# A change to a kernel

A Trainium2 kernel in Tile. Each change is traced through the code before it is run; then its result is given, and at the end why.

## The inputs

From the reference program:

~~~python
D_MODEL = 1024
BATCH = 1
SEQ = 1024
DEPTH = 1
MEM_LEN = 256
N_MLSTM_HEADS = 4
MLSTM_HEAD_DIM = 128
MLSTM_WIDTH = N_MLSTM_HEADS * MLSTM_HEAD_DIM
CONV_WIDTH = 4
MLSTM_CHUNK = 128
N_DIFF_HEADS = 4
DIFF_QK_DIM = 64
DIFF_V_DIM = 2 * DIFF_QK_DIM
DIFF_WIDTH = N_DIFF_HEADS * DIFF_V_DIM
Q_BLOCK = 128
N_MEM_HEADS = 4
MEM_HEAD_DIM = 128
MEM_WIDTH = N_MEM_HEADS * MEM_HEAD_DIM
MIX_WIDTH = MLSTM_WIDTH + DIFF_WIDTH + MEM_WIDTH
IN_WIDTHS = (MLSTM_WIDTH, MLSTM_WIDTH, MLSTM_WIDTH,
             2 * N_DIFF_HEADS * DIFF_QK_DIM, 2 * N_DIFF_HEADS * DIFF_QK_DIM, DIFF_WIDTH, DIFF_WIDTH,
             MEM_WIDTH, MEM_WIDTH)
IN_WIDTH = 4608
NORM_EPS = 1e-6
kernel_name = 'hybrid_mlstm_diffattn_memxattn'
_first_inputs = setup_inputs
_narrow_inputs = setup_inputs
~~~

The reference program's inputs, by name, type and shape:

~~~text
x: float32 [1, 1024, 1024]
mem: float32 [1, 256, 1024]
norm_g: float32 [1, 1024]
w_in: float32 [1, 1024, 4608]
conv_w: float32 [1, 4, 512]
conv_b: float32 [1, 512]
wq_m: float32 [1, 4, 128, 128]
wk_m: float32 [1, 4, 128, 128]
wv_m: float32 [1, 4, 128, 128]
w_if: float32 [1, 1536, 8]
b_if: float32 [1, 8]
mnorm_g: float32 [1, 512]
skip_m: float32 [1, 512]
lam_q1: float32 [1, 64]
lam_k1: float32 [1, 64]
lam_q2: float32 [1, 64]
lam_k2: float32 [1, 64]
dnorm_g: float32 [1, 512]
mem_norm_g: float32 [1, 1024]
w_mem_kv: float32 [1, 1024, 1024]
w_out: float32 [1, 1536, 1024]
final_g: float32 [1024]
~~~

## The kernel

This version passes the check below. Parts that the changes do not touch are left out, as marked.

~~~python
from contextlib import ExitStack
import concourse.bass as bass
import concourse.tile as tile
from concourse import mybir
from concourse.masks import make_identity
from concourse._compat import with_exitstack
F32 = mybir.dt.float32
F32R = mybir.dt.float32r
BF16 = mybir.dt.bfloat16
AF = mybir.ActivationFunctionType
ALU = mybir.AluOpType
AX = mybir.AxisListType
P = 128
S = 1024
D = 1024
NB = 8
H = 4
EPS = 1e-6
NEG = -1.0e30
LAM_INIT = 0.2
CS = float(P) ** -0.5
POOL_LO = ("wkm0", "wkm1")
BUFS = {"h": 16, "w": 8, "g": 5, "qk": 14, "vd": 4, "p": 4, "pT": 2}
WIDE = ("qk",)
C_XM, C_OM, C_ZM, C_QD, C_KD, C_VD, C_ZD, C_QC, C_ZC = [512 * i for i in range(9)]
@with_exitstack
def hybrid_layer(ctx: ExitStack, tc: tile.TileContext, x, mem, norm_g, w_in, conv_w, conv_b, wq_m, wk_m,
                 wv_m, w_if, b_if, mnorm_g, skip_m, lam_q1, lam_k1, lam_q2, lam_k2, dnorm_g, mem_norm_g,
                 w_mem_kv, w_out, final_g, out):
    nc = tc.nc
    act, dve, pool, pe = nc.scalar, nc.vector, nc.gpsimd, nc.tensor
    load = nc.sync.dma_start
    store = nc.sync.dma_start
    x, mem, w_in, w_mem_kv, w_out, out = x[0], mem[0], w_in[0], w_mem_kv[0], w_out[0], out[0]
    cst = ctx.enter_context(tc.tile_pool(name="cst", bufs=1))
    sm = ctx.enter_context(tc.tile_pool(name="sm", bufs=3))
    ps = ctx.enter_context(tc.tile_pool(name="ps", bufs=2, space=bass.MemoryType.PSUM))
    dr = ctx.enter_context(tc.tile_pool(name="dr", bufs=1, space=bass.MemoryType.DRAM))
    big = ctx.enter_context(tc.tile_pool(name="big", bufs=1))
    def slot(tag, name, dt=F32, n=1024):
        tile_ = big.tile([P, max(n, 1032) if tag in WIDE else n], dt, tag=tag, bufs=BUFS[tag], name=name)
        return tile_[:, :n] if tag in WIDE else tile_
    def half(name):
        return slot("g", name, n=512)
    def pj(name):
        return ps.tile([P, 512], F32, tag="pj", name=name)
    def po(name):
        return ps.tile([P, 512], F32, tag="o", name=name)
    def pbig(name):
        return ps.tile([P, 1024], F32, tag="s", name=name)
    act.preload_act_table_set("natural_log_exp_and_others")
    ident = cst.tile([P, P], F32, name="ident")
    make_identity(nc, ident)
    identb = cst.tile([P, P], BF16, name="identb")
    dve.tensor_copy(out=identb, in_=ident)
    maskb = cst.tile([P, P], BF16, name="maskb")
    dve.memset(maskb, 0.0)
    pool.affine_select(out=maskb, in_=maskb, pattern=[[-1, P]], compare_op=ALU.is_ge, fill=NEG, base=0,
                       channel_multiplier=1)
    mhalf = cst.tile([P, 8], F32, name="mhalf")
    dve.memset(mhalf, -0.5)
    def rsqrt_mean(dst, ssq, n, width, tag):
        t = sm.tile([P, 8], F32, tag="rs", name=f"rs_{tag}")
        dve.tensor_scalar(out=t[:, :width], in0=ssq, scalar1=1.0 / n, scalar2=EPS, op0=ALU.mult, op1=ALU.add)
        pool.tensor_tensor(out=dst, in0=t[:, :width], in1=mhalf[:, :width], op=ALU.pow)
    def split(dst_hi, dst_lo, src):
        act.activation(dst_hi, src, AF.Copy)
        dve.tensor_tensor(out=dst_lo, in0=src, in1=dst_hi.bitcast(F32), op=ALU.subtract)
    def split_w(hi, lo, raw, lo_eng=None):
        pool.tensor_scalar(out=hi, in0=raw, scalar1=1.0, scalar2=0.0, op0=ALU.mult, op1=ALU.add)
        (lo_eng or dve).tensor_tensor(out=lo, in0=raw, in1=hi.bitcast(F32), op=ALU.subtract)
    def sigmoid(dst, src, tmp):
        act.activation(tmp, src, AF.Exp, scale=-1.0)
        act.activation(tmp, tmp, AF.Ln, bias=1.0)
        act.activation(dst, tmp, AF.Exp, scale=-1.0)
    stream, raws = [], {}
    def plan_w(src, c0, tag, wide=False, wtag="w", rtag="w"):
        v = src.rearrange("(k p) c -> p k c", p=P)
        for g in range(2 if wide else 1):
            ap = v[:, 4 * g:4 * g + 4, c0:c0 + 256] if wide else v[:, :, c0:c0 + P]
            stream.append((f"{tag}{g}" if wide else tag, ap, 4 if wide else 8, wtag, rtag))
    for h in range(H):
        plan_w(w_mem_kv, h * P, f"wkm{h}")
    for cg in range(2):
        plan_w(w_mem_kv, 512 + 256 * cg, f"wvm{cg}", True, "qk")
    for h in range(H):
        plan_w(w_in, C_QC + h * P, f"wqc{h}")
        plan_w(w_in, C_ZC + h * P, f"wzc{h}")
    for h in range(H):
        plan_w(w_in, C_XM + h * P, f"wxm{h}")
    for cg in range(2):
        plan_w(w_in, C_OM + 256 * cg, f"wom{cg}", True)
    for h in range(H):
        plan_w(w_in, C_ZM + h * P, f"wzm{h}")
    for cg in range(2):
        plan_w(w_in, C_VD + 256 * cg, f"wvd{cg}", True)
    for n_, h in (("q", 0), ("k", 0), ("q", 1), ("k", 1), ("z", 0), ("q", 2), ("k", 2), ("z", 1), ("q", 3), ("k", 3), ("z", 2),
                  ("z", 3)):
        plan_w(w_in, {"q": C_QD, "k": C_KD, "z": C_ZD}[n_] + h * P, f"w{n_}d{h}")
    def fetch_w(n):
        while len(raws) < min(n, len(stream)):
            tag, ap, kk, _, rtag = stream[len(raws)]
            raw = raws[tag] = slot(rtag, f"{tag}r")
            load(out=raw.rearrange("p (k c) -> p k c", k=kk), in_=ap)
    def load_w(tag):
        i = [e[0] for e in stream].index(tag)
        fetch_w(i + 1 + {"wzc0": 1, "wqc1": 1, "wzc1": 0}.get(tag, 2))
        kk, wtag = stream[i][2:4]
        hi, lo = [slot(wtag, f"{tag}{part}", F32R) for part in range(2)]
        split_w(hi, lo, raws[tag], pool if tag in POOL_LO else None)
        return [v.rearrange("p (k c) -> p k c", k=kk) for v in (hi, lo)]
    def load_w256(tag):
        return [load_w(f"{tag}{g}") for g in range(2)]
    def hT_ap(t, k, part, c0, n):
        return hT[t, k // 2, part][:, k % 2, c0:c0 + n]
    def proj_T_steps(w, t, tag):
        acc = pj(tag)
        n = 0
        for k in range(8):
            for wp, hp in ((0, 0), (0, 1), (1, 0)):
                pe.matmul(acc, lhsT=w[wp][:, k, :], rhs=hT_ap(t, k, hp, 0, 512), start=n == 0, stop=n == 23)
                n += 1
                yield
        return acc
    def run(steps):
        while True:
            try:
                next(steps)
            except StopIteration as e:
                return e.value
    def proj_T(w, t, tag):
        return run(proj_T_steps(w, t, tag))
    def proj_N(w2, b, tag):
        acc = pj(tag)[:, :256]
        n = 0
        for k in range(8):
            for hp, wp in ((0, 0), (0, 1), (1, 0)):
                pe.matmul(acc, lhsT=hT_ap(b // 4, k, hp, (b % 4) * P, P), rhs=w2[k // 4][wp][:, k % 4, :],
                          start=n == 0, stop=n == 23)
                n += 1
        return acc
    Y = dr.tile([NB, P, 12, P], F32, name="Yd")
    def store_y(kt, t, ap):
        store(out=Y[4 * t:4 * t + 4, :, kt, :].rearrange("b p s -> p b s"),
              in_=ap.rearrange("p (b s) -> p b s", b=4))
    def norm_transpose(src, blocks, g_, tag, sink):
        gbc, gsrc = g_
        for b in blocks:
            xt = slot("p", f"{tag}x{b}")
            load(out=xt, in_=src[b * P:(b + 1) * P, :])
            if b == 0 and gsrc is not None:
                load(out=gbc, in_=gsrc[0].partition_broadcast(P))
            xn = slot("pT", f"{tag}n{b}")
            ssq = sm.tile([P, 1], F32, tag="ssq", name=f"{tag}ssq{b}")
            act.activation(xn, xt, AF.Square, accum_out=ssq)
            rstd = sm.tile([P, 1], F32, tag="rstd", name=f"{tag}rstd{b}")
            rsqrt_mean(rstd, ssq, D, 1, f"{tag}{b}")
            dve.scalar_tensor_tensor(out=xn, in0=xt, scalar=rstd, in1=gbc, op0=ALU.mult, op1=ALU.mult)
            pt = pbig(f"{tag}pt{b}")
            for k in range(8):
                pe.transpose(out=pt[:, k * P:(k + 1) * P], in_=xn[:, k * P:(k + 1) * P], identity=ident)
            for k0, kk, dhi, dlo in sink(b):
                split(dhi, dlo, pt[:, k0 * P:(k0 + kk) * P].rearrange("p (k t) -> p k t", k=kk))
    mT = [[slot("vd", f"mT{g}{part}", F32R).rearrange("p (k m) -> p k m", k=4) for part in range(2)]
          for g in range(2)]
    hT = {}
    for t in range(2):
        for kp in range(4):
            for part in range(2):
                hT[t, kp, part] = slot("h", f"hT{t}{kp}{part}", F32R).rearrange("p (k t) -> p k t", k=2)
    def m_sink(b):
        return [[4 * g, 4] + [mT[g][part][:, :, b * P:(b + 1) * P] for part in range(2)] for g in range(2)]
    def x_sink(b):
        c = slice((b % 4) * P, (b % 4 + 1) * P)
        return [[2 * kp, 2] + [hT[b // 4, kp, part][:, :, c] for part in range(2)] for kp in range(4)]
    mgbc = slot("qk", "mgbc")
    gbc = slot("qk", "gbc")
    norm_transpose(mem, range(2), (mgbc, mem_norm_g), "m", m_sink)
    kmh = slot("qk", "kmh", F32R).rearrange("p (h m) -> p h m", h=H)
    kml = slot("qk", "kml", F32R).rearrange("p (h m) -> p h m", h=H)
    vm = slot("qk", "vm").rearrange("p (b c) -> p b c", b=2)
    def km_head(h):
        w = load_w(f"wkm{h}")
        acc = pj(f"km{h}")[:, :256]
        n = 0
        for k in range(8):
            for wp, mp_ in ((0, 0), (0, 1), (1, 0)):
                pe.matmul(acc, lhsT=w[wp][:, k, :], rhs=mT[k // 4][mp_][:, k % 4, :], start=n == 0, stop=n == 23)
                n += 1
        split(kmh[:, h, :], kml[:, h, :], acc)
    def vm_cols(cg):
        w2 = load_w256(f"wvm{cg}")
        for b in range(2):
            acc = pj(f"vm{cg}{b}")[:, :256]
            n = 0
            for k in range(8):
                for mp_, wp in ((0, 0), (0, 1), (1, 0)):
                    pe.matmul(acc, lhsT=mT[k // 4][mp_][:, k % 4, b * P:(b + 1) * P],
                              rhs=w2[k // 4][wp][:, k % 4, :], start=n == 0, stop=n == 23)
                    n += 1
            act.activation(vm[:, b, cg * 256:(cg + 1) * 256], acc, AF.Copy)
    wcomb = cst.tile([P, 64], F32, name="wcomb")
    wqk = []
    def gate_weights():
        wif = half("wif")[:, :96].rearrange("p (g c) -> p g c", g=12)
        load(out=wif, in_=w_if[0].rearrange("(g p) c -> p g c", p=P))
        wsrc, wt = slot("p", "wsrc"), slot("pT", "wt")
        pc = po("wcp")
        both = slot("qk", "wqk", F32R)
        wqk.extend(both[:, i * 512:i * 512 + 512].rearrange("p (h e) -> p h e", h=H) for i in range(2))
        for g, src in enumerate((wq_m, wk_m, wv_m)):
            half_ = slice((g % 2) * 512, (g % 2) * 512 + 512)
            raw, wT = wsrc[:, half_], wt[:, half_]
            load(out=raw.rearrange("p (h e) -> p h e", h=H), in_=src[0].rearrange("h d e -> d h e"))
            pt = po(f"wtp{g}")
            for h in range(H):
                pe.transpose(out=pt[:, h * P:(h + 1) * P], in_=raw[:, h * P:(h + 1) * P], identity=ident)
            act.activation(wT, pt, AF.Copy)
            if g == 1:
                for h in range(H):
                    for i in range(2):
                        pe.matmul(pc[:, h * 8:h * 8 + 8], lhsT=wt[:, i * 512 + h * P:i * 512 + (h + 1) * P],
                                  rhs=wif[:, 4 * i + h, :], start=i == 0, stop=i == 1)
                pq = po("wqkp")
                for h in range(H):
                    pe.matmul(pq[:, h * P:(h + 1) * P], lhsT=wt[:, h * P:(h + 1) * P],
                              rhs=wt[:, 512 + h * P:512 + (h + 1) * P], start=True, stop=True)
                act.activation(raw, pq, AF.Copy, scale=CS)
                split(both[:, :512], both[:, 512:], raw)
        for h in range(H):
            pe.matmul(pc[:, 32 + h * 8:40 + h * 8], lhsT=wt[:, h * P:(h + 1) * P], rhs=wif[:, 8 + h, :], start=True,
                      stop=True)
        dve.tensor_copy(out=wcomb, in_=pc[:, :64])
    qc, szc = {}, {}
    wc_ = {}
    def cross_weights(h):
        qc[h] = slot("qk", f"qch{h}", F32R), slot("qk", f"qcl{h}", F32R)
        szc[h] = slot("qk", f"szc{h}", n=1032)[:, :1024]
        wc_[h] = load_w(f"wqc{h}"), load_w(f"wzc{h}")
    def cross_proj(h, t):
        (qh, ql), sz = qc[h], szc[h]
        c = slice(t * 512, t * 512 + 512)
        split(qh[:, c], ql[:, c], proj_T(wc_[h][0], t, f"qc{h}{t}"))
        acc = proj_T(wc_[h][1], t, f"zc{h}{t}")
        sigmoid(sz[:, c], acc, sz[:, c])
        dve.tensor_tensor(out=sz[:, c], in0=acc, in1=sz[:, c], op=ALU.mult)
    def cross_core(h, t):
        (qh, ql), sz = qc[h], szc[h]
        sc = pbig(f"sc{h}{t}").rearrange("p (b m) -> p b m", b=4)
        for b in range(4):
            tok = slice((4 * t + b) * P, (4 * t + b + 1) * P)
            for n, (a_, b_) in enumerate(((qh, kmh), (qh, kml), (ql, kmh))):
                pe.matmul(sc[:, b, :], lhsT=a_[:, tok], rhs=b_[:, h, :], start=n == 0, stop=n == 2)
        nb = sm.tile([P, 4], F32, tag="cnb", name=f"cnb{h}{t}")
        dve.tensor_reduce(out=nb, in_=sc, op=ALU.max, axis=AX.X)
        dve.tensor_scalar(out=nb, in0=nb, scalar1=-CS, scalar2=None, op0=ALU.mult)
        pr = slot("p", f"cp{h}{t}").rearrange("p (b m) -> p b m", b=4)
        sums = sm.tile([P, 4], F32, tag="csum", name=f"csum{h}{t}")
        for b in range(4):
            act.activation(pr[:, b, :], sc[:, b, :], AF.Exp, scale=CS, bias=nb[:, b:b + 1],
                           accum_out=sums[:, b:b + 1])
        dve.reciprocal(out=sums, in_=sums)
        for b in range(4):
            pool.tensor_scalar(out=pr[:, b, :], in0=pr[:, b, :], scalar1=sums[:, b:b + 1], scalar2=0.0,
                               op0=ALU.mult, op1=ALU.add)
        pT = [slot(t_, f"cpT{t_}{h}{t}", F32R).rearrange("p (m s) -> p m s", m=2) for t_ in ("p", "pT")]
        for m in range(2):
            pt = po(f"cpt{h}{t}{m}")
            for b in range(4):
                pe.transpose(out=pt[:, b * P:(b + 1) * P], in_=pr[:, b, m * P:(m + 1) * P], identity=ident)
            split(pT[0][:, m, :], pT[1][:, m, :], pt)
        acc = po(f"oc{h}{t}")
        for m in range(2):
            for n, (a_, b_) in enumerate(((vmh, 0), (vml, 0), (vmh, 1))):
                pe.matmul(acc, lhsT=a_[:, m, h * P:(h + 1) * P], rhs=pT[b_][:, m, :], start=m == 0 and n == 0,
                          stop=m == 1 and n == 2)
        c = slice(t * 512, t * 512 + 512)
        dve.tensor_tensor(out=sz[:, c], in0=acc, in1=sz[:, c], op=ALU.mult)
        store_y(4 + h, t, sz[:, c])
    def x_block(b):
        norm_transpose(x, (b,), (gbc, norm_g if b == 0 else None), "x", x_sink)
    km_head(0)
    km_head(1)
    x_block(0)
    km_head(2)
    x_block(1)
    km_head(3)
    x_block(2)
    vm_cols(0)
    x_block(3)
    vm_cols(1)
    cross_weights(0)
    x_block(4)
    cross_proj(0, 0)
    x_block(5)
    cross_weights(1)
    x_block(6)
    cross_proj(1, 0)
    x_block(7)
    vmh = slot("qk", "vmh", F32R).rearrange("p (b c) -> p b c", b=2)
    vml = slot("qk", "vml", F32R).rearrange("p (b c) -> p b c", b=2)
    split_w(vmh, vml, vm, pool)
    mn = cst.tile([P, H], F32, name="mn")
    sk = cst.tile([P, H], F32, name="sk")
    cb = cst.tile([P, H], F32, name="cb")
    cw = cst.tile([P, 4, H], F32, name="cw")
    bif = cst.tile([P, 8], F32, name="bif")
    load(out=mn, in_=mnorm_g[0].rearrange("(h p) -> p h", p=P))
    load(out=sk, in_=skip_m[0].rearrange("(h p) -> p h", p=P))
    load(out=cb, in_=conv_b[0].rearrange("(h p) -> p h", p=P))
    for k in range(4):
        load(out=cw[:, k, :], in_=conv_w[0][k].rearrange("(h p) -> p h", p=P))
    load(out=bif, in_=b_if[0].partition_broadcast(P))
    dnc = cst.tile([P, H], F32, name="dnc")
    load(out=dnc, in_=dnorm_g[0].rearrange("(h p) -> p h", p=P))
    dve.tensor_scalar(out=dnc, in0=dnc, scalar1=1.0 - LAM_INIT, scalar2=None, op0=ALU.mult)
    lamt = slot("p", "lamt")
    lamv = lamt[:, :256].rearrange("p (i e) -> p i e", i=4)
    for i, v in enumerate((lam_q1, lam_k1, lam_q2, lam_k2)):
        load(out=lamv[:, i, :], in_=v[0].partition_broadcast(P))
    nlam = cst.tile([P, 1], F32, name="nlam")
    lt = lamt[:, 256:384].rearrange("p (i e) -> p i e", i=2)
    ls = cst.tile([P, 2], F32, name="ls")
    for i in range(2):
        dve.tensor_tensor(out=lt[:, i, :], in0=lamv[:, 2 * i, :], in1=lamv[:, 2 * i + 1, :], op=ALU.mult)
    dve.tensor_reduce(out=ls, in_=lt, op=ALU.add, axis=AX.X)
    act.activation(ls, ls, AF.Exp)
    dve.tensor_tensor(out=nlam, in0=ls[:, 1:2], in1=ls[:, 0:1], op=ALU.subtract)
    dve.tensor_scalar(out=nlam, in0=nlam, scalar1=LAM_INIT, scalar2=None, op0=ALU.subtract)
    gate_weights()
    cross_proj(0, 1)
    cross_proj(1, 1)
    for h in range(H):
        if h > 1:
            cross_weights(h)
            for t in range(2):
                cross_proj(h, t)
        for t in range(2):
            cross_core(h, t)
    lo64, hi64 = slice(0, 64), slice(64, 128)
    QA, KA, KB, od_, ssq_, zg = {}, {}, {}, {}, {}, {}
    wd_ = {}
    def diff_w(tag):
        if tag not in wd_:
            wd_[tag] = load_w(tag)
        return wd_[tag]
    DW = ["wqd0", "wkd0", "wqd1", "wkd1", "wzd0", "wqd2", "wkd2", "wzd1", "wqd3", "wkd3", "wzd2", "wzd3"]
    def diff_w2(tag):
        w = diff_w(tag)
        i = DW.index(tag) + 1
        if i < len(DW):
            diff_w(DW[i])
        return w
    def proj_steps(h):
        w = diff_w2(f"wqd{h}")
        q = QA[h] = [slot("qk", f"QA{h}{m}", F32R) for m in range(2)]
        for t in range(2):
            c = slice(t * 512, t * 512 + 512)
            acc = yield from proj_T_steps(w, t, f"qd{h}{t}")
            for m, src, oth in ((0, lo64, hi64), (1, hi64, lo64)):
                act.activation(q[m][src, c], acc[src], AF.Copy, scale=0.125)
                dve.scalar_tensor_tensor(out=q[m][oth, c], in0=acc[src], scalar=0.125, in1=q[m][src, c].bitcast(F32),
                                         op0=ALU.mult, op1=ALU.subtract)
        w = diff_w2(f"wkd{h}")
        ka = KA[h] = [slot("qk", f"KA{h}{m}", F32R) for m in range(2)]
        kb = KB[h] = [slot("qk", f"KB{h}{m}", F32R) for m in range(2)]
        for t in range(2):
            c = slice(t * 512, t * 512 + 512)
            acc = yield from proj_T_steps(w, t, f"kd{h}{t}")
            for m, src, oth in ((0, lo64, hi64), (1, hi64, lo64)):
                for dst in (src, oth):
                    act.activation(ka[m][dst, c], acc[src], AF.Copy)
                for dst in (src, oth):
                    dve.tensor_tensor(out=kb[m][dst, c], in0=acc[src], in1=ka[m][src, c].bitcast(F32),
                                      op=ALU.subtract)
    def z_steps(h):
        w = diff_w2(f"wzd{h}")
        for t in (1, 0):
            acc = yield from proj_T_steps(w, t, f"zd{h}{t}")
            sg = zg[h, t] = half(f"szd{h}{t}")
            sigmoid(sg, acc, sg)
            dve.scalar_tensor_tensor(out=sg, in0=acc, scalar=dnc[:, h:h + 1], in1=sg, op0=ALU.mult, op1=ALU.mult)
    bk = {}
    def scores(h, j, m):
        if h not in od_:
            od_[h] = slot("qk", f"od{h}", n=1032)[:, :1024].rearrange("p (b c) -> p b c", b=NB)
            ssq_[h] = sm.tile([P, NB], F32, tag="dssq", name=f"dssq{h}")
        n = (j + 1) * P
        if m == 0:
            bk[h, j] = [sm.tile([P, 2], F32, tag=tg, name=f"{tg}{h}{j}") for tg in ("dnb", "dsum")] + [[]]
        nb, sums, pp = bk[h, j][:3]
        sc = pbig(f"ds{h}{j}{m}")
        lhs = QA[h][m][:, j * P:(j + 1) * P]
        for c0 in range(0, n, 512):
            w_ = min(512, n - c0)
            last = c0 + w_ == n
            pe.matmul(sc[:, c0:c0 + w_], lhsT=lhs, rhs=KA[h][m][:, c0:c0 + w_], start=True, stop=False)
            pe.matmul(sc[:, c0:c0 + w_], lhsT=lhs, rhs=KB[h][m][:, c0:c0 + w_], start=False, stop=not last)
            if last:
                pe.matmul(sc[:, n - P:n], lhsT=identb, rhs=maskb, start=False, stop=True)
        dve.tensor_reduce(out=nb[:, m:m + 1], in_=sc[:, :n], op=ALU.max, axis=AX.X, negate=True)
        p_ = slot("p", f"dp{h}{j}{m}")
        act.activation(p_[:, :n], sc[:, :n], AF.Exp, bias=nb[:, m:m + 1], accum_out=sums[:, m:m + 1])
        pp.append(p_)
        if m:
            rec = sm.tile([P, 3], F32, tag="drec", name=f"drec{h}{j}")
            bk[h, j].append(rec)
            dve.reciprocal(out=rec[:, :2], in_=sums)
            dve.scalar_tensor_tensor(out=rec[:, 2:3], in0=rec[:, 1:2], scalar=nlam, in1=sums[:, 0:1], op0=ALU.mult,
# ... lines 410 to 412 left out
    def turn(h, j):
        pp = bk[h, j][2]
        pT = slot("pT", f"dpT{h}{j}")
        bk[h, j].append(pT)
        for g in range(0, j + 1, 4):
            cnt = min(4, j + 1 - g)
            pt = po(f"dpt{h}{j}{g}")
            for i in range(cnt):
                pe.transpose(out=pt[:, i * P:(i + 1) * P], in_=pp[0][:, (g + i) * P:(g + i + 1) * P], identity=ident)
            if g:
                dve.tensor_copy(out=pT[:, g * P:(g + cnt) * P], in_=pt[:, :cnt * P])
            else:
                act.activation(pT[:, g * P:(g + cnt) * P], pt[:, :cnt * P], AF.Copy)
    def values(h, j):
        rec, pT = bk[h, j][3:]
        od, ssq = od_[h], ssq_[h]
        acc = po(f"dov{h}{j}")[:, :P]
        for i in range(j + 1):
            pe.matmul(acc, lhsT=pT[:, i * P:(i + 1) * P], rhs=vd[h][:, i, :], start=i == 0, stop=i == j)
        dve.tensor_scalar(out=od[:, j, :], in0=acc, scalar1=rec[:, 0:1], scalar2=None, op0=ALU.mult)
        sq = sm.tile([P, P], F32, tag="dsq", name=f"dsq{h}{j}", bufs=2)
        act.activation(sq, acc, AF.Square, scale=rec[:, 0:1], accum_out=ssq[:, j:j + 1])
    def diff_norm(h, ts):
        od = od_[h]
        b0, b1 = 4 * ts[0], 4 * ts[-1] + 4
        rstd = sm.tile([P, NB], F32, tag="drstd", name=f"drstd{h}{b0}")
        rsqrt_mean(rstd[:, b0:b1], ssq_[h][:, b0:b1], P, b1 - b0, f"d{h}{b0}")
        for j in range(b0, b1):
            pool.tensor_scalar(out=od[:, j, :], in0=od[:, j, :], scalar1=rstd[:, j:j + 1], scalar2=0.0,
                               op0=ALU.mult, op1=ALU.add)
    def diff_out(h, ts):
        for t in ts:
            sg = zg[h, t]
            pt = po(f"dot{h}{t}")
            for i in range(4):
                pe.transpose(out=pt[:, i * P:(i + 1) * P], in_=od_[h][:, 4 * t + i, :], identity=ident)
            dve.tensor_tensor(out=sg, in0=pt, in1=sg, op=ALU.mult)
            store_y(8 + h, t, sg)
    def vd_block(cg, b, w2):
        acc = proj_N(w2, b, f"vd{cg}{b}")
        act.activation(vd[2 * cg][:, b, :], acc[:, :P], AF.Copy)
        dve.tensor_copy(out=vd[2 * cg + 1][:, b, :], in_=acc[:, P:])
    SOd = [dr.tile([P, 512], F32, name=f"SOd{b}") for b in range(NB)]
    def om_cols(cg):
        w2 = load_w256(f"wom{cg}")
        for b in range(NB):
            acc = proj_N(w2, b, f"om{cg}{b}")
            so = half(f"so{cg}{b}")[:, :256]
            sigmoid(so, acc, so)
            store(out=SOd[b][:, cg * 256:(cg + 1) * 256], in_=so)
    xm, xcv = [], []
    for h in range(H):
        xm.append(slot("qk" if h < 3 else "vd", f"xm{h}"))
        xcv.append(slot("qk" if h < 3 else "vd", f"xcv{h}"))
    wkm, wvm = slot("qk", "wkm"), slot("qk", "wvm")
    wkc = wkm[:, :544].rearrange("p (h e) -> p h e", h=H)
    wvc = wvm[:, :544].rearrange("p (h e) -> p h e", h=H)
    SG = half("SG").rearrange("p (b k c) -> p b k c", b=NB, k=8)
    def mlstm_weights():
        pool.tensor_scalar(out=wkc[:, :, :P], in0=ident.unsqueeze(1).broadcast_to([P, H, P]), scalar1=1.0, scalar2=0.0,
                           op0=ALU.mult, op1=ALU.add)
        load(out=wvc[:, :, :P], in_=wv_m[0].rearrange("h d e -> d h e"))
        for i, dst in enumerate((wkc, wvc)):
            pool.tensor_scalar(out=dst[:, :, P:], in0=wcomb[:, 32 * i:32 * i + 32].rearrange("p (h c) -> p h c", h=H),
                               scalar1=1.0, scalar2=0.0, op0=ALU.mult, op1=ALU.add)
    QKd = dr.tile([NB, P, 2, H, P], F32, name="QKd")
    KVd = dr.tile([NB, P, 1032], F32, name="KVd")
    SZd = [dr.tile([4, P, 512], F32, name=f"SZd{t}") for t in range(2)]
    def xm_proj(h):
        w = load_w(f"wxm{h}")
        for t in range(2):
            act.activation(xm[h][:, t * 512:(t + 1) * 512], proj_T(w, t, f"xm{h}{t}"), AF.Copy)
        xc = xcv[h]
        act.activation(xc, xm[h], AF.Identity, scale=cw[:, 3, h:h + 1], bias=cb[:, h:h + 1])
        for k in range(3):
            d = 3 - k
            dve.scalar_tensor_tensor(out=xc[:, d:], in0=xm[h][:, :S - d], scalar=cw[:, k, h:h + 1], in1=xc[:, d:],
                                     op0=ALU.mult, op1=ALU.add)
        sg = slot("p", f"xsg{h}")
        sigmoid(sg, xc, sg)
        dve.tensor_tensor(out=xc, in0=xc, in1=sg, op=ALU.mult)
    def qk_head(h):
        xh, xl = slot("qk", f"xh{h}", F32R), slot("qk", f"xl{h}", F32R)
        split(xh, xl, xcv[h])
        store(out=QKd[:, :, 1, h, :].rearrange("b p s -> p b s"), in_=xcv[h].rearrange("p (b s) -> p b s", b=NB))
        tmp = slot("qk", f"qkt{h}")
        for t in range(2):
            c = slice(t * 512, t * 512 + 512)
            acc = po(f"qk{h}{t}")
            for n, (a_, b_) in enumerate(((0, xh), (0, xl), (1, xh))):
                pe.matmul(acc, lhsT=wqk[a_][:, h, :], rhs=b_[:, c], start=n == 0, stop=n == 2)
            act.activation(tmp[:, c], acc, AF.Copy)
        store(out=QKd[:, :, 0, h, :].rearrange("b p s -> p b s"), in_=tmp.rearrange("p (b s) -> p b s", b=NB))
    def kv_block(b):
# ... lines 507 to 510 left out
        sgv = SG[:, b].rearrange("p (s g h) c -> p s g h c", s=2, g=2)
        pk = [po(f"ka{b}{g}")[:, :272].rearrange("p (h c) -> p h c", h=2) for g in range(2)]
        pv = pbig(f"vb{b}")
        for h in range(H):
            pe.matmul(pk[h // 2][:, h % 2, :], lhsT=xcv[h][:, tok], rhs=wkc[:, h, :], start=True, stop=True)
        for h in range(H):
            o = (h // 2) * 512 + (h % 2) * 136
            pe.matmul(pv[:, o:o + 136], lhsT=xm[h][:, tok], rhs=wvc[:, h, :], start=True, stop=True)
        vb = pv.rearrange("p (g r) -> p g r", g=2)[:, :, :272].rearrange("p g (h c) -> p g h c", h=2)
        for g in range(2):
            act.activation(kv[:, g * 256:(g + 1) * 256].rearrange("p (h c) -> p h c", h=2), pk[g][:, :, :P], AF.Copy)
            dve.tensor_copy(out=sgv[:, 0, g], in_=pk[g][:, :, P:])
        dve.tensor_copy(out=v4, in_=vb[:, :, :, :P])
        dve.tensor_copy(out=sgv[:, 1], in_=vb[:, :, :, P:])
        store(out=KVd[b], in_=kv)
    RBd = dr.tile([NB, 2, H, P], F32, name="RBd")
    DCd = dr.tile([H, NB], F32, name="DCd")
    dec = cst.tile([P, H, NB], F32, name="dec")
    colA = cst.tile([P, NB, H], F32, name="colA")
    colW = cst.tile([P, NB, H], F32, name="colW")
    colE = cst.tile([P, NB, H], F32, name="colE")
    def gates():
        G = cst.tile([P, NB, 8], F32, name="G")
        dve.tensor_reduce(out=G, in_=SG.rearrange("p b k c -> p b c k"), op=ALU.add, axis=AX.X)
        dve.tensor_tensor(out=G, in0=G, in1=bif.unsqueeze(1).broadcast_to([P, NB, 8]), op=ALU.add)
        LF = cst.tile([P, NB, H], F32, name="LF")
        L2 = cst.tile([P, NB, H], F32, name="L2")
        act.activation(L2, G[:, :, 4:], AF.Abs)
        act.activation(L2, L2, AF.Exp, scale=-1.0)
        act.activation(L2, L2, AF.Ln, bias=1.0)
        dve.tensor_scalar(out=LF, in0=G[:, :, 4:], scalar1=0.0, scalar2=None, op0=ALU.min)
        dve.tensor_tensor(out=LF, in0=LF, in1=L2, op=ALU.subtract)
        pf, pi = pbig("pf"), pbig("pi")
        for b in range(NB):
            pe.transpose(out=pf[0:H, b * P:(b + 1) * P], in_=LF[:, b, :], identity=ident)
        for b in range(NB):
            pe.transpose(out=pi[0:H, b * P:(b + 1) * P], in_=G[:, b, 0:H], identity=ident)
        rb, rA = slot("vd", "rb"), slot("vd", "rA")
        rM, rd = slot("p", "rM"), slot("p", "rd")
        rneg, rint = slot("p", "rneg"), slot("p", "rint")
        cs_ = slot("pT", "cs")
        rows = lambda a: a[0:H]
        chk = lambda a: a[0:H].rearrange("p (b s) -> p b s", b=NB)
# ... lines 554 to 558 left out
        dve.tensor_tensor(out=rows(rA), in0=pi[0:H], in1=rows(rb), op=ALU.subtract)
        act.activation(chk(rneg)[:, 1:, 0], chk(rb)[:, :NB - 1, P - 1], AF.Copy)
        dve.tensor_tensor_scan(out=rows(rM), data0=rows(rneg), data1=rows(rA), initial=0.0, op0=ALU.add, op1=ALU.max)
        mp = cst.tile([H, NB], F32, name="mp")
        pool.memset(mp, 0.0)
        dve.tensor_tensor(out=mp[:, 1:], in0=chk(rb)[:, :NB - 1, P - 1], in1=chk(rM)[:, :NB - 1, P - 1], op=ALU.add)
        dve.tensor_tensor(out=chk(rint), in0=mp.unsqueeze(2).broadcast_to([H, NB, P]), in1=chk(rM), op=ALU.subtract)
        act.activation(rows(rint), rows(rint), AF.Exp)
        act.activation(rows(rd), rows(rM), AF.Copy, scale=-1.0)
        for g, row in enumerate((rd, rint)):
            store(out=RBd[:, g].rearrange("b h s -> h b s"), in_=chk(row))
        decr = cst.tile([H, NB], F32, name="decr")
        dve.tensor_copy(out=decr, in_=chk(rint)[:, :, P - 1])
        store(out=DCd, in_=decr)
        load(out=dec, in_=DCd.partition_broadcast(P))
        act.activation(cs_[0:H], rows(rA), AF.Copy)
        dve.tensor_tensor(out=cs_[32:32 + H].rearrange("p (b s) -> p b s", b=NB), in0=chk(rA),
                          in1=chk(rM)[:, :, P - 1:P].broadcast_to([H, NB, P]), op=ALU.subtract)
        dve.tensor_tensor(out=cs_[64:64 + H], in0=rows(rb), in1=rows(rM), op=ALU.add)
        pcol = pbig("pcol")
        for b in range(NB):
            pe.transpose(out=pcol[:, b * P:b * P + 96], in_=cs_[0:96, b * P:(b + 1) * P], identity=ident[0:96, 0:96])
        pcv = pcol.rearrange("p (b s) -> p b s", b=NB)
        dve.tensor_copy(out=colA, in_=pcv[:, :, 0:H])
# ... lines 583 to 595 left out
    def zm_head(h):
        w = load_w(f"wzm{h}")
        for t in range(2):
            acc = proj_T(w, t, f"zm{h}{t}")
            sg = half(f"szm{h}{t}")
            sigmoid(sg, acc, sg)
            dve.tensor_tensor(out=sg, in0=acc, in1=sg, op=ALU.mult)
            store(out=SZd[t][:, :, h * P:(h + 1) * P].rearrange("b p s -> p b s"),
                  in_=sg.rearrange("p (b s) -> p b s", b=4))
    hs = lambda a, h, o=0, n=P, st=P: a[:, o + h * st:o + h * st + n]
    ymr_ = {}
    ct_ = {-1: None}
    uu, cl_, so_ = {}, {}, {}
    def chunk_load(c):
        kv = slot("qk", f"kvc{c}", n=1032)
        load(out=kv, in_=KVd[c])
        t1 = slot("qk", f"t1{c}")
        load(out=t1, in_=QKd[c].rearrange("p g h s -> p (g h s)"))
        rbc = slot("qk", f"rbc{c}")
        load(out=rbc, in_=RBd[c].rearrange("g h s -> (g h s)").partition_broadcast(P))
        cl_[c] = kv, t1, rbc
    def out_load(c):
        soz = so_[c] = slot("qk", f"soz{c}")
        load(out=soz[:, :512], in_=SOd[c])
        load(out=soz[:, 512:], in_=SZd[c // 4][c % 4])
    wv_ = {}
    def chunk_a(c):
        kv, t1, rbc = cl_[c]
        wv_[c] = slot("qk", f"wc{c}", n=1032)
        pS = po(f"pS{c}")
        for h in range(H):
            pe.matmul(hs(pS, h), lhsT=hs(t1, h, 512), rhs=hs(t1, h), start=True, stop=True)
        for h in range(H):
            dve.tensor_scalar(out=hs(rbc, h), in0=hs(rbc, h), scalar1=colA[:, c, h:h + 1], scalar2=None, op0=ALU.add)
        pool.affine_select(out=rbc[:, :512].rearrange("p (h s) -> p h s", h=H),
                           in_=rbc[:, :512].rearrange("p (h s) -> p h s", h=H), pattern=[[0, H], [1, P]],
# ... lines 632 to 636 left out
        for h in range(H):
            pool.tensor_scalar(out=wav[:, h, :], in0=hs(kv, h, 512, 129, 130), scalar1=colW[:, c, h:h + 1],
                               scalar2=0.0, op0=ALU.mult, op1=ALU.add)
            pool.tensor_scalar(out=hs(t1, h, 512), in0=hs(t1, h, 512), scalar1=sk[:, h:h + 1], scalar2=0.0, op0=ALU.mult,
                               op1=ALU.add)
    def chunk_b(c):
# ... lines 643 to 664 left out
        r = sm.tile([P, 2, 2], F32, tag="mr", name=f"mr{c}")
# ... lines 666 to 673 left out
    def chunk_out(c):
# ... lines 675 to 678 left out
        mv = sm.tile([P, H, 2], F32, tag="mv", name=f"mv{c}")
        st = sm.tile([P, H, 6], F32, tag="bst", name=f"bst{c}")
# ... lines 681 to 684 left out
        rst = sm.tile([P, H], F32, tag="mrs", name=f"mrs{c}")
# ... lines 686 to 690 left out
        pt = po(f"mt{c}")
# ... lines 692 to 699 left out
    KORD = (4, 5, 0, 1, 2, 3)
    CORD = (4, 5, 6, 7, 0, 1, 2, 3)
    WO = [(kp, nh) for kp in KORD for nh in range(2)]
    def fetch_wo(n):
        wov = w_out.rearrange("(k p) c -> p k c", p=P)
        while len(wor_) < min(n, len(WO)):
            kp, nh = WO[len(wor_)]
            raw = wor_[kp, nh] = slot("vd" if len(wor_) % 5 < 3 else "qk", f"wor{kp}{nh}")
            load(out=raw.rearrange("p (k c) -> p k c", k=2),
                 in_=wov[:, 2 * kp:2 * kp + 2, nh * 512:(nh + 1) * 512])
    def split_wo(kps):
        for kp in kps:
            for nh in range(2):
                i = WO.index((kp, nh))
                fetch_wo(i + 5)
                hi, lo = wo[kp, nh] = [slot("w" if kp > 3 else "h", f"wo{kp}{nh}{part}", F32R) for part in range(2)]
                raw = wor_[kp, nh]
                if i < 6 and i % 2 == 0:
                    pool.tensor_scalar(out=hi, in0=raw, scalar1=1.0, scalar2=0.0, op0=ALU.mult, op1=ALU.add)
                else:
                    act.activation(hi, raw, AF.Copy)
                (pool if i < 6 else dve).tensor_tensor(out=lo, in0=raw, in1=hi.bitcast(F32), op=ALU.subtract)
    yp_, yd_, xr_, accs_ = {}, {}, {}, {}
    def y_load(c, rtag="p"):
        yr = slot(rtag, f"yr{c}")
        load(out=yr, in_=Y[c, :, 0:8, :].rearrange("p k s -> p (k s)"))
        yh, yl = yp_[c] = slot("qk", f"yh{c}", F32R), slot("qk", f"yl{c}", F32R)
        split(yh, yl, yr)
    def yd_load(c):
        yr = slot("p", f"ydr{c}")[:, :512]
        load(out=yr, in_=Y[c, :, 8:12, :].rearrange("p k s -> p (k s)"))
        yd = yd_[c] = slot("pT", f"yd{c}", F32R)
        split(yd[:, :512], yd[:, 512:], yr)
        xr = xr_[c] = slot("qk", f"xr{c}")
        load(out=xr, in_=x[c * P:(c + 1) * P, :])
    def product_steps(c, nh, kps, c0=0, n_=512, acc=None):
        if c == CORD[1] and (c, 0) not in accs_:
            two = pbig(f"op{c}")
# ... lines 738 to 741 left out
        for kp in kps:
# ... lines 743 to 752 left out
    def products(*a):
        run(product_steps(*a))
    def out_block(c, kps=KORD):
        xr = xr_[c]
        fs = sm.tile([P, 2], F32, tag="fssq", name=f"fssq{c}")
        fr = sm.tile([P, 1], F32, tag="rstd", name=f"frstd{c}")
        if c == CORD[-1]:
            xg = slot("qk", f"xg{c}")
            fs3 = sm.tile([P, 4], F32, tag="fssq3", name="fssq3", bufs=1)
# ... lines 762 to 811 left out
    ctx.enter_context(tc.manual_schedule(engines={mybir.EngineType.PE}))
    MM = 0.232
# ... lines 814 to 816 left out
    def fill(n):
        while n > 0 and todo:
            try:
                next(todo[0])
                n -= 1
            except StopIteration:
                todo.pop(0)
        return n
    def step(blk, n):
# ... lines 826 to 838 left out
        pend["V"], pend["T"] = pend["T"], blk
    def stage(blocks, n_mm, after=None):
        span = n_mm * MM + sum(block_us(j) for _, j in blocks)
        done, used = 0.0, 0
        for i, (h, j) in enumerate(blocks):
            want = max(0, round(((i + 1) * span / len(blocks) - done - block_us(j)) / MM))
            want = min(want, n_mm - used)
            step((h, j), want)
            used += want
            done += want * MM + block_us(j)
            if after:
                after(i)
    def tail(h):
        def f(i):
            if i == 1 and h:
                diff_norm(h - 1, (0, 1))
            if i == 3 and h:
                diff_out(h - 1, (0, 1))
        return f
    JS = (0, 7, 1, 6, 2, 5, 3, 4)
# ... lines 859 to 890 left out
    load(out=fg, in_=final_g.partition_broadcast(P))
# ... lines 892 to 898 left out
_INS = ['x', 'mem', 'norm_g', 'w_in', 'conv_w', 'conv_b', 'wq_m', 'wk_m', 'wv_m', 'w_if', 'b_if', 'mnorm_g', 'skip_m',
        'lam_q1', 'lam_k1', 'lam_q2', 'lam_k2', 'dnorm_g', 'mem_norm_g', 'w_mem_kv', 'w_out', 'final_g']
_OUTS = [((1, 1024, 1024), 'float32')]
def kernel(**inputs):
# ... lines 903 to 909 left out
    for name in _INS:
        a = _np.ascontiguousarray(inputs[name])
        arrays[f"in_{name}_dram"] = a
        args.append(nc.dram_tensor(f"in_{name}_dram", a.shape, _mybir.dt.from_np(a.dtype), kind="ExternalInput").ap())
    for i, (shape, dtype) in enumerate(_OUTS):
        dt = _mybir.dt.from_np(_np.dtype(dtype))
        args.append(nc.dram_tensor(f"out_{i}_dram", shape, dt, kind="ExternalOutput").ap())
# ... lines 917 to 922 left out
~~~

## The check

Each version is built for the chip and then run in the instruction-level simulator with its race detector on. The run must end, and the outputs must be finite and agree with the reference within bounds. A version can fail by a data race, a semaphore race, a deadlock, NaN or inf, wrong values, a read of memory that it has not written, or a refusal by the build. The simulator fills memory that was never written with NaN and refuses most reads of bytes that still belong to an earlier tile. Tile gives a tile its slot at its first write; tiles of one tag take their slots in the order in which the code first writes them, while other ready work may be reordered; a deadlock over slots is found when the kernel is built.

## Change 1, to the kernel above

~~~diff
--- before.py
+++ after.py
@@ -80,9 +80,9 @@
             ap = v[:, 4 * g:4 * g + 4, c0:c0 + 256] if wide else v[:, :, c0:c0 + P]
             stream.append((f"{tag}{g}" if wide else tag, ap, 4 if wide else 8, wtag, rtag))
     for h in range(H):
-        plan_w(w_mem_kv, h * P, f"wkm{h}")
+        plan_w(w_mem_kv, h * P, f"wkm{h}", rtag="h")
     for cg in range(2):
-        plan_w(w_mem_kv, 512 + 256 * cg, f"wvm{cg}", True, "qk")
+        plan_w(w_mem_kv, 512 + 256 * cg, f"wvm{cg}", True, "qk", "h")
     for h in range(H):
         plan_w(w_in, C_QC + h * P, f"wqc{h}")
         plan_w(w_in, C_ZC + h * P, f"wzc{h}")
@@ -143,31 +143,29 @@
     def store_y(kt, t, ap):
         store(out=Y[4 * t:4 * t + 4, :, kt, :].rearrange("b p s -> p b s"),
               in_=ap.rearrange("p (b s) -> p b s", b=4))
-    def norm_transpose(src, blocks, g_, tag, sink):
-        gbc, gsrc = g_
-        for b in blocks:
-            xt = slot("p", f"{tag}x{b}")
-            load(out=xt, in_=src[b * P:(b + 1) * P, :])
-            if b == 0 and gsrc is not None:
-                load(out=gbc, in_=gsrc[0].partition_broadcast(P))
-            xn = slot("pT", f"{tag}n{b}")
-            ssq = sm.tile([P, 1], F32, tag="ssq", name=f"{tag}ssq{b}")
-            act.activation(xn, xt, AF.Square, accum_out=ssq)
-            rstd = sm.tile([P, 1], F32, tag="rstd", name=f"{tag}rstd{b}")
-            rsqrt_mean(rstd, ssq, D, 1, f"{tag}{b}")
-            dve.scalar_tensor_tensor(out=xn, in0=xt, scalar=rstd, in1=gbc, op0=ALU.mult, op1=ALU.mult)
-            pt = pbig(f"{tag}pt{b}")
-            for k in range(8):
-                pe.transpose(out=pt[:, k * P:(k + 1) * P], in_=xn[:, k * P:(k + 1) * P], identity=ident)
-            for k0, kk, dhi, dlo in sink(b):
-                split(dhi, dlo, pt[:, k0 * P:(k0 + kk) * P].rearrange("p (k t) -> p k t", k=kk))
+    def norm_load(src, b, tag):
+        xt = slot("p", f"{tag}x{b}")
+        load(out=xt, in_=src[b * P:(b + 1) * P, :])
+        return xt
+    def norm_mul(xt, b, gbc, tag):
+        xn = slot("pT", f"{tag}n{b}")
+        ssq = sm.tile([P, 1], F32, tag="ssq", name=f"{tag}ssq{b}")
+        act.activation(xn, xt, AF.Square, accum_out=ssq)
+        rstd = sm.tile([P, 1], F32, tag="rstd", name=f"{tag}rstd{b}")
+        rsqrt_mean(rstd, ssq, D, 1, f"{tag}{b}")
+        dve.scalar_tensor_tensor(out=xn, in0=xt, scalar=rstd, in1=gbc, op0=ALU.mult, op1=ALU.mult)
+        return xn
+    def norm_turn(xn, b, tag, sink, pt=None):
+        pt = pbig(f"{tag}pt{b}") if pt is None else pt
+        for k in range(8):
+            pe.transpose(out=pt[:, k * P:(k + 1) * P], in_=xn[:, k * P:(k + 1) * P], identity=ident)
+        for k0, kk, dhi, dlo in sink(b):
+            split(dhi, dlo, pt[:, k0 * P:(k0 + kk) * P].rearrange("p (k t) -> p k t", k=kk))
+    def busy(pt, n):
+        for _ in range(n):
+            pe.matmul(pt[:, :512], lhsT=identb, rhs=identb.unsqueeze(1).broadcast_to([P, 4, P]), start=True, stop=True)
     mT = [[slot("vd", f"mT{g}{part}", F32R).rearrange("p (k m) -> p k m", k=4) for part in range(2)]
           for g in range(2)]
-    hT = {}
-    for t in range(2):
-        for kp in range(4):
-            for part in range(2):
-                hT[t, kp, part] = slot("h", f"hT{t}{kp}{part}", F32R).rearrange("p (k t) -> p k t", k=2)
     def m_sink(b):
         return [[4 * g, 4] + [mT[g][part][:, :, b * P:(b + 1) * P] for part in range(2)] for g in range(2)]
     def x_sink(b):
@@ -175,7 +173,28 @@
         return [[2 * kp, 2] + [hT[b // 4, kp, part][:, :, c] for part in range(2)] for kp in range(4)]
     mgbc = slot("qk", "mgbc")
     gbc = slot("qk", "gbc")
-    norm_transpose(mem, range(2), (mgbc, mem_norm_g), "m", m_sink)
+    xt_ = {}
+    order = ExitStack()
+    order.enter_context(tc.manual_schedule(engines={mybir.EngineType.PE}))
+    mx = [norm_load(mem, 0, "m")]
+    load(out=mgbc, in_=mem_norm_g[0].partition_broadcast(P))
+    mx.append(norm_load(mem, 1, "m"))
+    grow, ones = slot("h", "grow")[0:1], half("ones")[0:1, :P]
+    nc.scalar.dma_start(out=grow, in_=norm_g)
+    dve.memset(ones, 1.0)
+    fetch_w(2)
+    xt_[0] = norm_load(x, 0, "x")
+    fetch_w(4)
+    xt_[1] = norm_load(x, 1, "x")
+    fetch_w(8)
+    mp_ = pbig("mpt0")
+    busy(mp_, 16)
+    norm_turn(norm_mul(mx[0], 0, mgbc, "m"), 0, "m", m_sink, mp_)
+    gp = [pj(f"gp{i}") for i in range(2)]
+    for i in range(2):
+        pe.matmul(gp[i], lhsT=ones, rhs=grow[:, i * 512:(i + 1) * 512], start=True, stop=True)
+        act.activation(gbc[:, i * 512:(i + 1) * 512], gp[i], AF.Copy)
+    norm_turn(norm_mul(mx[1], 1, mgbc, "m"), 1, "m", m_sink)
     kmh = slot("qk", "kmh", F32R).rearrange("p (h m) -> p h m", h=H)
     kml = slot("qk", "kml", F32R).rearrange("p (h m) -> p h m", h=H)
     vm = slot("qk", "vm").rearrange("p (b c) -> p b c", b=2)
@@ -277,8 +296,16 @@
         c = slice(t * 512, t * 512 + 512)
         dve.tensor_tensor(out=sz[:, c], in0=acc, in1=sz[:, c], op=ALU.mult)
         store_y(4 + h, t, sz[:, c])
+    hT = {}
+    def hT_slots(t):
+        for kp in range(4):
+            for part in range(2):
+                hT[t, kp, part] = slot("h", f"hT{t}{kp}{part}", F32R).rearrange("p (k t) -> p k t", k=2)
+    hT_slots(0)
     def x_block(b):
-        norm_transpose(x, (b,), (gbc, norm_g if b == 0 else None), "x", x_sink)
+        if b not in xt_:
+            xt_[b] = norm_load(x, b, "x")
+        norm_turn(norm_mul(xt_[b], b, gbc, "x"), b, "x", x_sink)
     km_head(0)
     km_head(1)
     x_block(0)
@@ -289,30 +316,30 @@
     vm_cols(0)
     x_block(3)
     vm_cols(1)
+    hT_slots(1)
     cross_weights(0)
     x_block(4)
+    x_block(5)
     cross_proj(0, 0)
-    x_block(5)
+    x_block(6)
+    x_block(7)
+    cross_proj(0, 1)
+    order.close()
     cross_weights(1)
-    x_block(6)
     cross_proj(1, 0)
-    x_block(7)
     vmh = slot("qk", "vmh", F32R).rearrange("p (b c) -> p b c", b=2)
     vml = slot("qk", "vml", F32R).rearrange("p (b c) -> p b c", b=2)
     split_w(vmh, vml, vm, pool)
-    mn = cst.tile([P, H], F32, name="mn")
-    sk = cst.tile([P, H], F32, name="sk")
-    cb = cst.tile([P, H], F32, name="cb")
-    cw = cst.tile([P, 4, H], F32, name="cw")
+    vrow = half("vrow")[0:32, :P]
+    for i, v in enumerate((mnorm_g[0], skip_m[0], conv_b[0], *(conv_w[0][k] for k in range(4)), dnorm_g[0])):
+        load(out=vrow[4 * i:4 * i + 4, :], in_=v.rearrange("(h p) -> h p", p=P))
+    pv_ = po("vcols")
+    pe.transpose(out=pv_[:, :32], in_=vrow, identity=ident[0:32, 0:32])
+    vcol = cst.tile([P, 8, H], F32, name="vcol")
+    dve.tensor_copy(out=vcol, in_=pv_[:, :32].rearrange("p (i h) -> p i h", i=8))
+    mn, sk, cb, cw, dnc = vcol[:, 0], vcol[:, 1], vcol[:, 2], vcol[:, 3:7], vcol[:, 7]
     bif = cst.tile([P, 8], F32, name="bif")
-    load(out=mn, in_=mnorm_g[0].rearrange("(h p) -> p h", p=P))
-    load(out=sk, in_=skip_m[0].rearrange("(h p) -> p h", p=P))
-    load(out=cb, in_=conv_b[0].rearrange("(h p) -> p h", p=P))
-    for k in range(4):
-        load(out=cw[:, k, :], in_=conv_w[0][k].rearrange("(h p) -> p h", p=P))
     load(out=bif, in_=b_if[0].partition_broadcast(P))
-    dnc = cst.tile([P, H], F32, name="dnc")
-    load(out=dnc, in_=dnorm_g[0].rearrange("(h p) -> p h", p=P))
     dve.tensor_scalar(out=dnc, in0=dnc, scalar1=1.0 - LAM_INIT, scalar2=None, op0=ALU.mult)
     lamt = slot("p", "lamt")
     lamv = lamt[:, :256].rearrange("p (i e) -> p i e", i=4)
@@ -328,7 +355,6 @@
     dve.tensor_tensor(out=nlam, in0=ls[:, 1:2], in1=ls[:, 0:1], op=ALU.subtract)
     dve.tensor_scalar(out=nlam, in0=nlam, scalar1=LAM_INIT, scalar2=None, op0=ALU.subtract)
     gate_weights()
-    cross_proj(0, 1)
     cross_proj(1, 1)
     for h in range(H):
         if h > 1:
~~~

### Trace

1. Hunks in order.
 - plan_w: raw tiles of wkm0..3 and the four wvm entries move from tag "w" to tag "h".
 - norm_transpose becomes norm_load (tag "p"), norm_mul ("pT", sm) and norm_turn ("s" PSUM). busy is added. The early hT creation goes.
 - Prologue: PE manual schedule opened through `order`; mem and x loads, fetch_w(2/4/8), grow ("h"), ones ("g"), 16 busy matmuls, gp0/gp1 (tag "pj"), gbc built on chip.
 - hT_slots(t) is called twice; x_block takes preloaded tiles.
 - Block order: x5..x7 and cross_proj(0,1) come before cross_weights(1); `order.close()`.
 - Column vectors: eight row loads into vrow ("g"), one transpose into po("vcols"), vcol [P,8,4] in cst; mn, sk, cb, cw, dnc become views.
 - The later cross_proj(0,1) is dropped.

2. Tag "h", 16 slots. Can it starve? First writes: grow 1, then fetch_w(8) takes stream entries 0..7, which are wkm0..3, wvm00, wvm01, wvm10, wvm11: tiles 2..9. No ninth entry is on "h", since wqc0 keeps rtag "w". x_block(0) writes hT t=0: tiles 10..17. Tiles 10..16 take the seven free slots; tile 17 needs one release. grow's last readers are the two gp matmuls, which stand before every x transpose in PE order, and wkm0r is freed by split_w in km_head(0). Neither depends on hT.

3. hT t=1: tiles 18..25 first written at x_block(4). Total 25 against 16 needs nine releases: grow and eight raws. The last raw, wvm11r, is read by split_w inside vm_cols(1), before hT_slots(1). hT t=0 stays live with 8, so 8+8=16 exactly. No raw on "h" is read after that. The fit is exact and closes.

4. Tag "w", 8 slots. wkm0..3 hi/lo are tiles 1..8. load_w("wvm10") has i=6, fetch_w(9): wqc0r is tile 9, waiting on wkm0 hi, last read by km_head(0). load_w("wvm11"), i=7, fetch_w(10): wzc0r. load_w("wqc0"), i=8, fetch_w(11): wqc1r, then hi/lo 12, 13; wzc0 fetches nothing new (9+1+1=11), hi/lo 14, 15. These need wkm0..3 mostly released, and all km heads are earlier in PE order. cross_weights(1): fetch_w(12) gives wzc1r, tile 16; hi/lo 17..20. The wqc0 and wzc0 raws are free after their splits, and the head-0 pairs are free after cross_proj(0,1), now earlier. Closed with more room than the old order, where the head-0 pairs were still needed.

5. Tag "p", 4 slots: mem0, mem1, x0, x1 fill it. x2 waits for mem0, last read by norm_mul(mx[0]). It is loaded in x_block(2), after that. Can an earlier load on the sync queue block something the release needs? mem0, mgbc, mem1, wkm0, wkm1, x0, wkm2, wkm3, x1 and the wvm raws all take fresh slots. Closed. "pT" has 2: mn0, mn1, xn0; mn0 is freed by its transposes, which precede.

6. Tag "qk", 14 slots: mgbc, gbc, kmh, kml, four wvm0 halves, vm, four wvm1 halves make 13, then qch0, qcl0, szc0. mgbc is free after norm_mul(mx[1]) and the wvm0 halves after vm_cols(0). Later live: gbc until x7, kmh, kml, vm, three for head 0, three for head 1, vmh, vml: 12. Closed.

7. PSUM. Does busy disturb mpt0? It writes mp_[:, :512], one bank, 2048 bytes, with start and stop both True, bf16 operands on both sides. Moving size is 4*128=512, the one-bank limit. norm_turn then transposes k=0..7 into all 1024 columns on the same engine, before split reads. The Trainium skill's PSUM page says matmul writes land in issue order, and a transpose here is a non-accumulating overwrite. No reader sees busy's values. The output is [P,512] while the moving view is [P,4,P]: equal in element count, different in rank. The step-0 dimension is only a read. Partition dimension stays first.

8. gp matmuls: lhsT ones [1,128] F32, rhs grow [1,512] F32, out [128,512] F32; both start at partition 0. Who writes them? dve.memset fills ones, and the ACT-queue DMA fills all 1024 elements of grow from norm_g [1,1024]. Product 1.0*g with K=1 gives g on every partition. act copies columns 0..511 and 512..1023 of gbc: fully written before norm_mul(xt_[0]). gp0 and gp1 take both "pj" slots; km0 waits for gp0's copy, which needs only the matmul. Closed.

9. PE program order under `order`: busy, mem0 transposes, gp, mem1, km0, km1, x0, km2, x1, km3, x2, vm0, x3, vm1, x4, x5, qc/zc(0,0), x6, x7, qc/zc(0,1). Is any input produced by later PE work? km reads mT, written by both mem splits. vm reads mT too. (0,0) needs x0..x3; (0,1) needs x4..x7. All earlier. "s" has two slots, each freed by its splits on ACT and VectorE. The stack is closed before the later enter of the same manual mode, so they do not nest.

10. Names: hT is assigned before any call of x_sink or hT_ap. Block 3 uses hT[0,...]; block 4 uses hT[1,...], created just above. x0 and x1 come from xt_; x2..x7 load in x_block. The mem gain source is loaded unconditionally; x's gain comes from gp. No missing load.

11. Column vectors. i=0 writes rows 0..3, i=3 (conv_w k=0) rows 12..15, i=7 (dnorm) rows 28..31. Tuple length 1+1+1+4+1=8, rows 32. Each source has 512 elements, viewed as [4,128]; row 4i+h, column p holds v[h*128+p]. The transpose with ident[0:32,0:32] gives pv_[p, 4i+h], and the copy gives vcol[p,i,h]: the old "(h p) -> p h" layout. mn=0, sk=1, cb=2, cw=3:7, dnc=7 match the tuple. cw[:, k, h:h+1] keeps its rank. Scaling dnc touches index 7 only. All 32 rows are written before the transpose, so no NaN enters. VectorE reads one PSUM input into SBUF: legal. mn is used in omitted chunk lines, where its shape [P,4] is unchanged.

12. Removed cross_proj(0,1): done once, earlier, with szc0 and qch0/qcl0 columns 512..1023 still written before cross_core(0,1). "g" gains ones and vrow, both short-lived, against 5 slots. cst shrinks.

13. Weighing. Tag "h" with an exact 16 is the riskiest reuse; split_w of wvm11 before hT_slots(1) closes it. The remaining doubt is whether the builder takes busy's [P,4,P] moving view for a [P,512] output; no printed line contradicts it. No race, unwritten read or cycle was found, so the forecast is a pass.

Verdict before the run: it passes the check (chance of passing: 86 in 100).

### Result

The version passed the check.

## Why change 1 passed

A near version deadlocked:

~~~text
DeadlockException: Deadlock detected!
Tile wzc11_691 (needed by I-693, InstTensorTensor from kernel.py::71) is waiting for a slot of tag 'w' of pool 'big' (bufs=8); all of that tag's slots are held by wqc00_563, wqc01_564, wqc10_686, wqc11_687, wzc00_567, wzc01_568, wzc10_690, wzc1r_684.
If the tiles on a line above must be live at the same time, raise bufs= for their tag or give some of them another tag.
  line 941, in kernel: with _tile.TileContext(nc, schedule_with_timeline_sim=True) as tc:
~~~

From that version to this one:

~~~diff
--- before.py
+++ after.py
@@ -298,8 +298,9 @@
         store_y(4 + h, t, sz[:, c])
     hT = {}
-    for t in range(2):
+    def hT_slots(t):
         for kp in range(4):
             for part in range(2):
                 hT[t, kp, part] = slot("h", f"hT{t}{kp}{part}", F32R).rearrange("p (k t) -> p k t", k=2)
+    hT_slots(0)
     def x_block(b):
         if b not in xt_:
@@ -316,13 +317,15 @@
     x_block(3)
     vm_cols(1)
+    hT_slots(1)
     cross_weights(0)
     x_block(4)
+    x_block(5)
     cross_proj(0, 0)
-    x_block(5)
+    x_block(6)
+    x_block(7)
+    cross_proj(0, 1)
+    order.close()
     cross_weights(1)
-    x_block(6)
     cross_proj(1, 0)
-    x_block(7)
-    order.close()
     vmh = slot("qk", "vmh", F32R).rearrange("p (b c) -> p b c", b=2)
     vml = slot("qk", "vml", F32R).rearrange("p (b c) -> p b c", b=2)
@@ -353,5 +356,4 @@
     dve.tensor_scalar(out=nlam, in0=nlam, scalar1=LAM_INIT, scalar2=None, op0=ALU.subtract)
     gate_weights()
-    cross_proj(0, 1)
     cross_proj(1, 1)
     for h in range(H):
~~~

The tightest place is tag "w", with eight slots. When head 1's weights load, the `wqc0` and `wzc0` hi/lo pairs hold four slots. `wqc1` hi/lo, `wzc1` hi and `wzc1r` make eight, so `wzc11` needs one of the head-0 tiles released.

Here `cross_proj(0, 1)`, the last reader of both head-0 pairs, stands before `cross_weights(1)`. `x_block(6)` and `x_block(7)` move ahead of it to supply its `hT` blocks. The four slots can therefore be released without any head-1 work.

The near version's message lists exactly those eight holders and `wzc11_691` waiting. There `cross_weights(1)` and `cross_proj(1, 0)` stand inside `order`, and `cross_proj(0, 1)` comes only after `gate_weights()`. In the fixed PE order, the third matmul of zc10, pair `(1, 0)`, needs `wzc11`, while the readers that would free head 0 need the `hT` blocks of `x_block(7)`, whose transposes stand behind it. That this matmul closes the cycle is likely; the message names the tile and holders, not the matmul.

The kernel before the change also had the late `cross_proj(0, 1)`. PE was not yet under manual order there, so those matmuls could likely be taken ahead. The rule on slots comes from the message; the order comes from the code.

On a chip. No chip run of this version is shown, and a pass in the simulator leaves that open.

The trace in hindsight. The forecast was right. Step 4 decided it: head-0 pairs "free after cross_proj(0,1), now earlier". Its tile numbers 9 to 20 recount correctly, as do 25 tiles and nine releases in step 3, and 12 live in step 6. It did not say that under a fixed PE order like the near version's the late `cross_proj(0, 1)` can close a cycle.

Step 12 says "cst shrinks", which holds only through padding. The five old tiles hold 4+4+4+16+4 = 32 floats, 128 bytes per partition; `vcol` holds 8*4 = 32, the same payload. Tile pads an SBUF tile to a multiple of 32 bytes per partition, so the old five take 4*32 + 64 = 192 bytes and `vcol` takes 128. Step 13 ranks tag "h" as "the riskiest reuse"; the near version's failure was on "w", already full at eight.

The result settles for the checker the doubt over the [P,4,P] moving view in `busy`. Step 11 touched left-out chunk lines only for the use of `mn`.

To carry over. When a change puts an engine under manual order, count the slots held at each weight load and check that the last readers of the old weights stand before any instruction on that engine that needs the new ones.
